# A change to a kernel

A Trainium2 kernel in raw Bass. Each change is traced through the code before it is run; then its result is given, and at the end why.

## The inputs

From the reference program:

~~~python
D_MODEL = 1024
BATCH = 1
SEQ = 1024
DEPTH = 1
MIX_WIDTH = D_MODEL
CONV_WIDTH = MIX_WIDTH // 2
CONV_GROUPS = 8
CONV_GROUP_DIM = CONV_WIDTH // CONV_GROUPS
CONV_K = 3
SB_WIDTH = MIX_WIDTH - CONV_WIDTH
SB_HEADS = 8
SB_HEAD_DIM = SB_WIDTH // SB_HEADS
Q_BLOCK = 128
PROJ_WIDTH = 3 * CONV_WIDTH + 3 * SB_WIDTH
N_GROUPS = 4
EXPERTS_PER_GROUP = 8
N_EXPERTS = N_GROUPS * EXPERTS_PER_GROUP
TOP_K = 2
D_EXPERT = D_MODEL // 2
DISPATCH_BLOCK = 256
EPS = 1e-6
kernel_name = "hymba_conv_stickbreak_hiermoe"
_drawn_inputs = setup_inputs
def setup_inputs(seed: int = 0) -> dict:
    key = jax.random.key(seed)
    ks = jax.random.split(key, 20)
    f32 = jnp.float32
    nrm = lambda k, shape, s: jax.random.normal(k, shape, f32) * s
    gain = lambda k, shape: 1.0 + 0.02 * jax.random.normal(k, shape, f32)
    return {
        "x": jax.random.normal(ks[0], (BATCH, SEQ, D_MODEL), f32),
        "norm_mix_w": gain(ks[1], (DEPTH, D_MODEL)),
        "w_in": nrm(ks[2], (DEPTH, D_MODEL, PROJ_WIDTH), D_MODEL ** -0.5),
        "conv_w": nrm(ks[3], (DEPTH, CONV_K, CONV_WIDTH), CONV_K ** -0.5),
        "q_norm_w": gain(ks[4], (DEPTH, SB_HEAD_DIM)),
        "k_norm_w": gain(ks[5], (DEPTH, SB_HEAD_DIM)),
        "group_norm_conv_w": gain(ks[6], (DEPTH, CONV_GROUPS, CONV_GROUP_DIM)),
        "group_norm_attn_w": gain(ks[7], (DEPTH, SB_HEADS, SB_HEAD_DIM)),
        "w_out": nrm(ks[8], (DEPTH, MIX_WIDTH, D_MODEL), MIX_WIDTH ** -0.5),
        "norm_ffn_w": gain(ks[9], (DEPTH, D_MODEL)),
        "w_group": nrm(ks[10], (DEPTH, D_MODEL, N_GROUPS), D_MODEL ** -0.5),
        "b_group": nrm(ks[11], (DEPTH, N_GROUPS), 0.01),
        "w_expert": nrm(ks[12], (DEPTH, D_MODEL, N_EXPERTS), D_MODEL ** -0.5),
        "b_expert": nrm(ks[13], (DEPTH, N_EXPERTS), 0.01),
        "w1": nrm(ks[14], (DEPTH, N_EXPERTS, D_MODEL, D_EXPERT), D_MODEL ** -0.5),
        "w3": nrm(ks[15], (DEPTH, N_EXPERTS, D_MODEL, D_EXPERT), D_MODEL ** -0.5),
        "w2": nrm(ks[16], (DEPTH, N_EXPERTS, D_EXPERT, D_MODEL), D_EXPERT ** -0.5),
    }
def setup_inputs(seed=0):
    import zlib
    import numpy as np
    out = dict(_drawn_inputs(seed))
    spreads = {}
    factors = {'q_norm_w': 4.857,
     'k_norm_w': 4.541,
     'group_norm_conv_w': 3.256,
     'group_norm_attn_w': 3.355,
     'norm_ffn_w': 3.024,
     'b_group': 6.345,
     'b_expert': 5.432}
    for name, (base, spread) in spreads.items():
        noise = np.random.default_rng([zlib.crc32(name.encode()), seed]).standard_normal(out[name].shape)
        drawn = base * np.exp(spread * noise) if base else spread * noise
        out[name] = __import__('jax').numpy.asarray(drawn.astype(out[name].dtype))
    for name, factor in factors.items():
        out[name] = (out[name] * factor).astype(out[name].dtype)
    return out
~~~

## The kernel

This version passes the check below. Parts that the changes do not touch are left out, as marked.

~~~python
from contextlib import ExitStack
import concourse.bass as bass
from concourse import mybir
F32 = mybir.dt.float32
F32R = mybir.dt.float32r
BF16 = mybir.dt.bfloat16
I32 = mybir.dt.int32
U32 = mybir.dt.uint32
ALU = mybir.AluOpType
ACT = mybir.ActivationFunctionType
AX = mybir.AxisListType
P = 128
BANK = 512
EPS = 1e-6
MASKED = -1e30
KIB = 1024
CHUNKS = (("k", 0), ("q", 0), ("c", 0), ("h", 0),
          ("k", 1), ("q", 1), ("b", 0), ("c", 1),
          ("k", 2), ("q", 2), ("h", 1), ("b", 1),
          ("k", 3), ("q", 3), ("c", 2), ("h", 2),
# ... lines 21 to 28 stand in the diff
    S, D = x.shape[1], x.shape[2]
    KT = D // P
    NT = S // P
    CW = conv_w.shape[2]
    CB = CW // P
    TAPS = conv_w.shape[1]
    HD = q_norm_w.shape[1]
    NCH = w_in.shape[2] // CW
    HALVES = S // BANK
    NG = w_group.shape[2]
    NE = w_expert.shape[2]
    EPG = NE // NG
    F = w1.shape[3]
    FT = F // P
    PAIRS = 2 * S
    NBLK = S // P
    OVER = PAIRS // P - 1
    LOG = NG + NE
    assert D == S == KT * P and CW == 4 * P and NCH == 6 and HALVES == 2 and F == BANK
# ... lines 48 to 54 left out
    xn2_rows = nc.dram_tensor("xn2_rows", (S, D), F32, kind="Internal").ap()
    y_rows = nc.dram_tensor("y_rows", (PAIRS, D), F32, kind="Internal").ap()
    with ExitStack() as ctx:
        sem = lambda name: ctx.enter_context(nc.semaphore(name))
        ps_t = ctx.enter_context(nc.psum_tensor("ps", [P, 8, BANK], F32))
        ps = ps_t[:]
        psf = ps.rearrange("p a b -> p (a b)")
# ... lines 62 to 65 left out
        def at(name, kib, shape, dt=F32):
# ... lines 67 to 71 left out
            assert name not in names and kib * KIB + size <= ROOM, name
            names.add(name)
            return nc.alloc_sbuf_tensor_at(name, shape, dt, offset=int(base + kib * KIB))[:]
        xnT_hi = at("xnT_hi", 0, [P, KT, S], F32R)
        xnT_lo = at("xnT_lo", 32, [P, KT, S], F32R)
# ... lines 77 to 87 left out
        q_hi = [at(f"q_hi{i}", 80 + 16 * i, [P, S], F32R) for i in range(2)]
        q_lo = [at(f"q_lo{i}", 84 + 16 * i, [P, S], F32R) for i in range(2)]
        k_hi = [at(f"k_hi{i}", 88 + 16 * i, [P, S], F32R) for i in range(2)]
        k_sq = [at(f"k_sq{i}", 88 + 16 * i, [P, S]) for i in range(2)]
        k_lo = [at(f"k_lo{i}", 92 + 16 * i, [P, S], F32R) for i in range(2)]
        k_new = [at(f"k_new{i}", 92 + 16 * i, [P, S]) for i in range(2)]
        soft = [at(f"soft{i}", 112 + 4 * i, [P, S]) for i in range(2)]
        kept = [at(f"kept{i}", 120 + 4 * i, [P, S]) for i in range(2)]
        y_mix = at("y_mix", 128, [P, 2 * CB, S])
        probsT = [at(f"probsT{i}", 160 + 4 * i, [P, NT, P]) for i in range(2)]
        u = at("u", 184, [P, S + TAPS - 1])
        conv_sq = at("conv_sq", 188.125, [P, S])
        q_sq = at("q_sq", 192.125, [P, S])
# ... lines 101 to 107 left out
        last_sq = at("last_sq", 112, [P, S])
        g2b = at("g2b", 160, [P, D])
        x2 = at("x2", 164.5, [P, NT, D])
        W1 = [at(f"W1_{i}", kib, [P, KT, F]) for i, kib in enumerate((112, 16))]
        W3 = [at(f"W3_{i}", kib, [P, KT, F]) for i, kib in enumerate((96, 32))]
        W2 = [at(f"W2_{i}", kib, [P, FT, D]) for i, kib in enumerate((0, 48))]
        small = [int(196.5 * KIB)]
        def keep(name, shape, dt=F32):
# ... lines 116 to 120 left out
            assert small[0] <= ROOM
            return at(name, kib, shape, dt)
        start_at = keep("start_at", [P, S])
        ident = start_at[:, S - P:S]
# ... lines 125 to 134 left out
        q_scale = [keep(f"q_scale{i}", [P, NT, 2]) for i in range(2)]
        q_minus = [keep(f"q_minus{i}", [P, NT, 2]) for i in range(2)]
# ... lines 137 to 184 left out
        scored = sem("scored")
        kept_made = sem("kept_made")
        z_read = sem("z_read")
        multiplied = sem("multiplied")
        weighed = sem("weighed")
        turned = sem("turned")
        turned_read = sem("turned_read")
        valued = sem("valued")
        out_read = sem("out_read")
        w_out_in = [sem(f"w_out_in{j}") for j in range(CB)]
        w_out_hi_made = sem("w_out_hi_made")
        router_in = sem("router_in")
# ... lines 197 to 223 stand in the diff
                    z_done += [z_done[-1] + 1, z_done[-1] + 3]
                if p:
                    sum_rows[p] = len(z_done)
                    for _ in joint_rows[p]:
# ... lines 228 to 234 stand in the diff
        row_gain = lambda r: gain_conv[:, r:r + 1] if r < CB else gain_attn[:, r - CB:r - CB + 1]
        rows_before = {1: 0, 2: 2, 3: 4}
        conv_done = {0: 1, 1: 2, 2: 3, 3: 4}
        chunk_of = {c: i for i, c in enumerate(CHUNKS)}
        with nc.Block(no_gpsimd_drain=True) as block:
            @block.sync
            def _(sp):
# ... lines 242 to 247 left out
                def load_chunk(c):
                    kind, j = CHUNKS[c]
                    cols = slice(W_IN_BLOCK[kind] * CW + j * P, W_IN_BLOCK[kind] * CW + (j + 1) * P)
                    if c >= 2:
                        sp.wait_ge(filled, 2 * (c - 1))
                    sp.dma_start(w_raw[c % 2], w_in_v[:, :, cols]).then_inc(w_landed[c % 2], 16)
                load_chunk(0)
                load_chunk(1)
                for m in range(2, NT):
                    sp.wait_ge(x_scaled, m - 1)
                    sp.dma_start(xt[m % 2], xv[m]).then_inc(x_landed[m % 2], 16)
                    if m == 2:
                        for h in range(2):
                            rows = slice(h * HD, (h + 1) * HD)
# ... lines 262 to 281 left out
            def _(pool):
                pool.memset(start_at, 0.0).then_inc(consts_made, 1)
                pool.memset(same_head, 0.0).then_inc(consts_made, 1)
                for b in range(2):
                    pool.memset(soft[b][:, S - 1:S], 0.0).then_inc(soft_ends, 1)
# ... lines 287 to 289 left out
                pool.affine_select(out=ident, in_=ident, compare_op=ALU.not_equal, fill=1.0, base=0,
                                   pattern=[[-1, P]], channel_multiplier=1).then_inc(consts_made, 1)
                pool.wait_ge(consts_made, 5)
                pool.memset(same_head[0:HD, 0:HD], 1.0).then_inc(consts_made, 1)
                pool.wait_ge(consts_made, 6)
                pool.memset(same_head[HD:P, HD:P], 1.0).then_inc(consts_made, 1)
# ... lines 296 to 304 left out
                for p in range(NPAIR):
# ... lines 306 to 313 left out
            def _(pe):
                def turn_x(m):
# ... lines 316 to 319 left out
                    for k in range(KT):
                        t = pe.transpose(psf[:, b * D + k * P:b * D + (k + 1) * P], xn[b][:, k:D:KT], ident)
                    t.then_inc(x_turned, 1)
                def make_v(m):
# ... lines 324 to 326 left out
                    rows = slice(m * P, (m + 1) * P)
                    o = ps[:, 4 + m % 2]
                    for k in range(KT):
# ... lines 330 to 333 left out
                        mm = pe.matmul(o, xnT_lo[:, k, rows], wv_hi[:, k], start=False, stop=(k == KT - 1))
                    mm.then_inc(v_filled, 1)
                def project(first, last):
                    for i in range(first, last):
                        g, (k, term) = i // TICKS, divmod(i % TICKS, 3)
                        c, h = divmod(g, 2)
                        if i % TICKS == 0:
# ... lines 341 to 344 left out
                            elif g >= 2:
                                pe.wait_ge(bank_read[g % 2], g // 2)
                        w = (w_hi, w_hi, w_lo)[term][c % 2][:, k]
                        r = (xnT_hi, xnT_lo, xnT_hi)[term][:, k, h * BANK:(h + 1) * BANK]
                        mm = pe.matmul(ps[:, group_bank(g)], w, r, start=(i % TICKS == 0), stop=(i % TICKS == TICKS - 1))
                        if i % TICKS == TICKS - 1:
                            mm.then_inc(filled, 1)
                def sums_of_qk(r):
                    use = sum_qk[r]
                    pe.wait_ge(q_squared, 2 * r + 2)
                    if r:
                        pe.wait_ge(z_read, z_done[use - 2])
                    for m in range(NT):
                        mm = pe.matmul(Z(use, 0)[:, 2 * m:2 * m + 2], q_sq[:, m * P:(m + 1) * P], same_head[:, 0:P:HD], start=True, stop=True)
                    mm.then_inc(sums_made, 1)
                    pe.wait_ge(k_squared, 2 * r + 2)
                    if r:
                        pe.wait_ge(z_read, z_done[use - 1])
                    for h in range(2):
                        pe.matmul(Z(use + 1, h), same_head, k_sq[r % 2][:, h * BANK:(h + 1) * BANK], start=True, stop=True).then_inc(sums_made, 1)
                def sums_of_rows(p):
                    for i, (row, sq) in enumerate(joint_rows[p]):
                        pe.wait_ge(rows_squared, rows_before[p] + i + 1)
                        pe.wait_ge(z_read, z_done[sum_rows[p] + i - 2])
# ... lines 369 to 381 stand in the diff
                                rows = slice(h * HD, (h + 1) * HD)
                                mm = pe.matmul(Z(z_first[n] + hf, h)[:, 0:c1 - c0], q2[qs][rows, cols], k2[ks][rows, c0:c1],
                                               start=(i == 0), stop=(i == 2))
# ... lines 385 to 409 stand in the diff
                for m in range(NT):
                    if m + 1 < NT:
                        turn_x(m + 1)
                    make_v(m)
                project(0, 5 * TICKS)
                sums_of_qk(0)
                project(5 * TICKS, PRE_GROUPS * TICKS)
# ... lines 417 to 423 stand in the diff
                        values(n - 1)
                    turn(n, 0)
                    project(ticks_by(n, 0), ticks_by(n, 1))
                    turn(n, 1)
                    if r == JOIN[p]:
                        if p + 1 < NPAIR:
                            sums_of_qk(p + 1)
# ... lines 431 to 433 left out
                values(UNITS - 1)
            @block.scalar
            def _(act):
                def table(i):
                    act.add_instruction(mybir.InstLoadActFuncSet(name=nc.get_next_instruction_name(), engine=act.engine, act_func_set_id=i, ins=[], outs=[]))
                def square_x(m):
# ... lines 440 to 443 left out
                    act.activation(rt[:, b:b + 1], ss[:, b:b + 1], ACT.Sqrt, bias=eps, scale=1.0 / D).then_inc(x_rooted, 1)
                def x_hi(m):
                    act.wait_ge(x_turned, m + 1)
                    act.activation(xnT_hi[:, :, m * P:(m + 1) * P], psf[:, m % 2 * D:(m % 2 + 1) * D].rearrange("p (k t) -> p k t", k=KT),
                                   ACT.Copy).then_inc(x_hi_made, 1)
                def v_out(m):
                    act.wait_ge(v_filled, m + 1)
                    act.activation(v[:, m], ps[:, 4 + m % 2], ACT.Copy).then_inc(v_read, 1)
                def take(g):
                    kind, j = CHUNKS[g // 2]
                    h, o = g % 2, ps[:, group_bank(g)]
                    half = slice(h * BANK, (h + 1) * BANK)
                    if kind not in ("k", "q"):
                        return
# ... lines 458 to 464 stand in the diff
                        if h == 0 and j:
                            act.wait_ge(k_scaled, j)
                        act.activation(q_sq[:, half], o, ACT.Square).then_inc(q_squared, 1)
                        act.activation(q_hi[j % 2][:, half], o, ACT.Copy).then_inc(q_hi_made, 1)
                def roots_of_qk(r):
                    n_sums = 3 * r + sum(2 * len(joint_rows[p]) for p in range(1, r - 1))
                    act.wait_ge(sums_made, n_sums + 1)
                    act.activation(q_log.rearrange("p t h -> p (t h)"), Z(sum_qk[r], 0)[:, 0:2 * NT], ACT.Ln, bias=eps, scale=1.0 / HD).then_inc(z_read, 1)
                    for h in range(2):
                        act.wait_ge(sums_made, n_sums + 2 + h)
                        act.activation(q_sq[:, h * BANK:(h + 1) * BANK], Z(sum_qk[r] + 1, h), ACT.Ln, bias=eps, scale=1.0 / HD).then_inc(z_read, 1)
                    act.wait_ge(z_read, z_done[sum_qk[r] + 1])
                    act.activation(q_scale[r % 2], q_log, ACT.Exp, scale=-0.5).then_inc(q_inverse, 1)
                    act.activation(q_sq, q_sq, ACT.Exp, scale=-0.5).then_inc(k_inverse, 1)
                def roots_of_rows(p):
                    n_sums = 3 * min(p + 2, NPAIR) + sum(2 * len(joint_rows[r]) for r in range(1, p))
                    for i, (row, sq) in enumerate(joint_rows[p]):
                        for h in range(2):
                            act.wait_ge(sums_made, n_sums + 2 * i + h + 1)
                            act.activation(sq[:, h * BANK:(h + 1) * BANK], Z(sum_rows[p] + i, h), ACT.Ln, bias=eps, scale=1.0 / HD).then_inc(z_read, 1)
                    act.wait_ge(z_read, z_done[sum_rows[p] + len(joint_rows[p]) - 1])
                    for i, (row, sq) in enumerate(joint_rows[p]):
                        act.activation(sq, sq, ACT.Exp, scale=-0.5).then_inc(rows_inverse, 1)
                def square_row(p, i):
                    row, sq = joint_rows[p][i]
# ... lines 490 to 496 stand in the diff
                    else:
                        for b in range(2):
# ... lines 499 to 525 stand in the diff
                    act.activation(y_mix[:, CB + i // 2, hf * BANK:(hf + 1) * BANK], ps[:, VB], ACT.Copy).then_inc(out_read, 1)
                act.wait_ge(consts_made, 7)
                square_x(0)
                square_x(1)
                for i in range(4):
                    act.wait_ge(wv_landed[i], 16)
                    act.activation(wv_hi[:, 2 * i:2 * i + 2], wv_raw[:, 2 * i:2 * i + 2], ACT.Copy).then_inc(wv_hi_made, 1)
# ... lines 533 to 539 left out
                v_out(NT - 2)
                v_out(NT - 1)
                for g in range(4):
                    take(g)
                table(6)
                roots_of_qk(0)
                table(2)
# ... lines 547 to 553 stand in the diff
                    if p and r in (2, 3):
                        square_row(p, r - 2)
                    if p == NPAIR - 1 and r == JOIN[p]:
                        square_row(p, 2)
                    for h in range(2):
# ... lines 559 to 566 stand in the diff
                            roots_of_qk(p + 1)
# ... lines 568 to 574 stand in the diff
                    b = m % 2
                    dve.wait_ge(x_rooted, m + 1)
                    dve.reciprocal(rr[:, b:b + 1], rt[:, b:b + 1]).then_inc(x_inverse, 1)
                    dve.wait_ge(x_inverse, m + 1)
                    if m >= 2:
                        dve.wait_ge(x_turned, m - 1)
                    dve.scalar_tensor_tensor(xn[b], xt[b], rr[:, b:b + 1], g1b, ALU.mult, ALU.mult).then_inc(x_scaled, 1)
                def x_lo(m):
                    dve.wait_ge(x_hi_made, m + 1)
                    cols = slice(m * P, (m + 1) * P)
                    dve.tensor_tensor(xnT_lo[:, :, cols], psf[:, m % 2 * D:(m % 2 + 1) * D].rearrange("p (k t) -> p k t", k=KT),
                                      xnT_hi[:, :, cols].bitcast(F32), ALU.subtract).then_inc(x_lo_made, 1)
                def v_weights_lo(i):
                    dve.wait_ge(wv_hi_made, i + 1)
                    ks = slice(2 * i, 2 * i + 2)
# ... lines 590 to 593 left out
                def take(g):
                    kind, j = CHUNKS[g // 2]
                    h, o = g % 2, ps[:, group_bank(g)]
                    half = slice(h * BANK, (h + 1) * BANK)
                    if kind == "k":
                        return
                    dve.wait_ge(filled, g + 1)
                    if kind == "q":
                        dve.wait_ge(q_hi_made, 2 * j + h + 1)
                        dve.tensor_tensor(q_lo[j % 2][:, half], o, q_hi[j % 2][:, half].bitcast(F32), ALU.subtract).then_inc(bank_read[g % 2], 1)
                    elif kind == "c":
                        if h == 0 and j:
                            dve.wait_ge(conv_step, 3 * j)
                        dve.tensor_copy(u[:, TAPS - 1 + h * BANK:TAPS - 1 + (h + 1) * BANK], o).then_inc(bank_read[g % 2], 1)
                    elif kind == "h":
                        c = chunk_of["c", j]
                        dve.wait_ge(bank_read[h], c + 1)
                        dst = u[:, TAPS - 1 + h * BANK:TAPS - 1 + (h + 1) * BANK]
                        dve.tensor_tensor(dst, o, dst, ALU.mult).then_inc(bank_read[g % 2], 1)
                        if h == 1:
                            for b in range(2):
                                dve.wait_ge(bank_read[b], g // 2 + 1)
                            dve.tensor_scalar(y_mix[:, j], u[:, 0:S], taps[:, 0, j:j + 1], None, ALU.mult).then_inc(conv_step, 1)
                            for tap in range(1, TAPS):
                                dve.wait_ge(conv_step, 3 * j + tap)
                                dve.scalar_tensor_tensor(y_mix[:, j], u[:, tap:tap + S], taps[:, tap, j:j + 1], y_mix[:, j],
                                                         ALU.mult, ALU.add).then_inc(conv_step, 1)
                    else:
                        dve.wait_ge(conv_step, 3 * j + 3)
                        dve.tensor_tensor(y_mix[:, j, half], o, y_mix[:, j, half], ALU.mult).then_inc(bank_read[g % 2], 1)
                def scale_keys(r):
                    dve.wait_ge(q_inverse, r + 1)
                    dve.tensor_scalar(q_minus[r % 2], q_scale[r % 2], -1.0, None, ALU.mult).then_inc(q_minus_made, 1)
                    dve.wait_ge(k_inverse, r + 1)
                    dve.scalar_tensor_tensor(k_new[r % 2], k_new[r % 2], k_gain, q_sq, ALU.mult, ALU.mult).then_inc(k_scaled, 1)
                def keys_lo(r):
                    dve.wait_ge(k_hi_made, r + 1)
                    dve.tensor_tensor(k_lo[r % 2], k_new[r % 2], k_hi[r % 2].bitcast(F32), ALU.subtract).then_inc(k_ready, 1)
                def scale_rows(p):
                    for i, (row, sq) in enumerate(joint_rows[p]):
# ... lines 634 to 649 stand in the diff
                scale_x(1)
                v_weights_lo(1)
                x_lo(0)
                v_weights_lo(2)
                v_weights_lo(3)
                x_lo(1)
                for m in range(2, NT):
# ... lines 657 to 663 left out
                dve.tensor_scalar(k_gain, k_gain, float(HD) ** -0.5, None, ALU.mult).then_inc(gain_made, 1)
                dve.wait_ge(gain_made, 1)
                dve.tensor_tensor(k_gain, k_gain, q_gain, ALU.mult).then_inc(gain_made, 1)
                dve.wait_ge(gain_made, 2)
                chunk_lo(2)
                for g in range(2, 4):
                    take(g)
                chunk_lo(3)
                take(4)
                scale_keys(0)
                take(5)
                keys_lo(0)
                take(6)
                chunk_lo(4)
                take(7)
                weigh(0, 0)
# ... lines 680 to 686 stand in the diff
                    for g in groups_in(n, 0):
                        take(g)
                    if r == JOIN[p] + 1 and p + 1 < NPAIR:
                        scale_keys(p + 1)
                    if n + 1 < UNITS:
                        weigh(n + 1, 0)
                    if r == JOIN[p] + 1 and p + 1 < NPAIR:
                        keys_lo(p + 1)
                    if n:
                        for g in groups_in(n - 1, 1):
                            if g % 2 and g // 2 + 2 < len(CHUNKS):
                                chunk_lo(g // 2 + 2)
                    if p and r == JOIN[p] + 1:
                        scale_rows(p)
                    if n + 1 < UNITS:
# ... lines 702 to 721 left out
        LAST = 2 * CB - 1
        with nc.Block(no_gpsimd_drain=True) as block:
# ... lines 724 to 747 left out
            def _(pe):
                def multiply(m, h, chunks):
                    o = ps[:, 2 * (m % 2) + h]
                    cols = slice(h * BANK, (h + 1) * BANK)
                    for c in chunks:
                        pe.matmul(o, yT_hi[m % 2][:, c], w_out_hi[:, c, cols], start=(c == 0), stop=False)
                        pe.matmul(o, yT_hi[m % 2][:, c], w_out_lo[:, c, cols], start=False, stop=False)
                        mm = pe.matmul(o, yT_lo[m % 2][:, c], w_out_hi[:, c, cols], start=False, stop=(c == LAST))
                    if c == LAST:
                        mm.then_inc(mixed, 1)
                def turn(m):
# ... lines 759 to 761 left out
                    for k in range(KT):
                        mm = pe.transpose(psf[:, 4 * BANK + k * P:4 * BANK + (k + 1) * P], xn2[m % 2][:, k:D:KT], ident)
                    mm.then_inc(xn2_turned, 1)
                def route(m):
# ... lines 766 to 768 left out
                    for k in range(KT):
                        mm = pe.matmul(ps[:, 6 + m % 2, 0:LOG], xn2T[m % 2][:, k], router_w[:, k], start=(k == 0), stop=(k == KT - 1))
                    mm.then_inc(logits_summed, 1)
                pe.wait_ge(y_lo_made, 1)
                for c in range(LAST):
                    if c == 3:
                        pe.wait_ge(s_n2["squared"], 1)
                        for h in range(2):
                            pe.matmul(ps[:, 4 + h], same_head, last_sq[:, h * BANK:(h + 1) * BANK], start=True, stop=True).then_inc(s_n2["summed"], 1)
# ... lines 778 to 796 left out
            def _(act):
                act.activation(last_sq, y_mix[:, LAST], ACT.Square).then_inc(s_n2["squared"], 1)
                act.add_instruction(mybir.InstLoadActFuncSet(name=nc.get_next_instruction_name(), engine=act.engine, act_func_set_id=6, ins=[], outs=[]))
                for h in range(2):
                    act.wait_ge(s_n2["summed"], h + 1)
                    act.activation(last_sq[:, h * BANK:(h + 1) * BANK], ps[:, 4 + h], ACT.Ln, bias=eps, scale=1.0 / HD).then_inc(s_n2["logged"], 1)
                act.wait_ge(s_n2["logged"], 2)
                act.activation(last_sq, last_sq, ACT.Exp, scale=-0.5).then_inc(s_n2["inverted"], 1)
                def turned_out(m):
# ... lines 806 to 808 left out
                    act.activation(xn2T[m % 2].rearrange("p k t -> p (k t)"), psf[:, 4 * BANK:6 * BANK], ACT.Copy).then_inc(xn2T_made, 1)
                def square(m):
# ... lines 811 to 817 left out
                    act.activation(rt[:, b:b + 1], ss[:, b:b + 1], ACT.Sqrt, bias=eps, scale=1.0 / D).then_inc(x2_rooted, 1)
# ... lines 819 to 824 left out
            def _(dve):
# ... lines 826 to 831 left out
                def add(m):
                    b = m % 2
                    for h in range(2):
                        dve.wait_ge(mixed, 2 * m + h + 1)
                        half = x2[:, m, h * BANK:(h + 1) * BANK]
                        dve.tensor_tensor(half, ps[:, 2 * b + h], half, ALU.add).then_inc(x2_made, 1)
# ... lines 838 to 840 left out
                    dve.scalar_tensor_tensor(xn2[b], x2[:, m], rr[:, b:b + 1], g2b, ALU.mult, ALU.mult).then_inc(xn2_made, 1)
                def bias(m):
                    dve.wait_ge(logits_summed, m + 1)
                    dve.tensor_tensor(logits[:, m], ps[:, 6 + m % 2, 0:LOG], router_b, ALU.add).then_inc(logits_made, 1)
                w_out_rest(0)
                dve.wait_ge(y_hi_made, 1)
                y_lo(0, slice(0, LAST))
# ... lines 848 to 850 left out
                dve.scalar_tensor_tensor(y_mix[:, LAST], y_mix[:, LAST], gain_attn[:, CB - 1:CB], last_sq, ALU.mult, ALU.mult).then_inc(s_n2["scaled"], 1)
                w_out_rest(7)
                dve.wait_ge(y_hi_made, 2)
                y_lo(1, slice(0, LAST))
                for m in range(2):
                    dve.wait_ge(y_hi_made, m + 3)
                    y_lo(m, slice(LAST, LAST + 1))
# ... lines 858 to 860 left out
                for m in range(NT):
                    add(m)
                    if m + 2 < NT:
                        dve.wait_ge(y_hi_made, m + 5)
                        y_lo(m + 2, slice(0, 2 * CB))
# ... lines 866 to 869 left out
        def place(name, shape, dt=F32):
# ... lines 871 to 875 left out
            assert room[0] <= 164.5 * KIB
# ... lines 877 to 882 left out
        before = place("before", [P, P], BF16)
# ... lines 884 to 927 left out
        with nc.Block(no_gpsimd_drain=True) as block:
# ... lines 929 to 953 left out
            def _(pe):
                pe.wait_ge(iotas, 7)
                pe.wait_ge(choosing, 28)
                for m in range(NT):
                    pe.matmul(ps[:, 0, m * NE:(m + 1) * NE], before, chosen[:, m], start=True, stop=(m == 0))
                    for j in range(m):
                        pe.matmul(ps[:, 0, m * NE:(m + 1) * NE], ones, chosen[:, j], start=False, stop=(j == m - 1))
                for j in range(NT):
                    mm = pe.matmul(ps[:, 1, 0:NE], ones, chosen[:, j], start=(j == 0), stop=(j == NT - 1))
                mm.then_inc(counted, 1)
                for n in range(PAIRS // P):
                    pe.wait_ge(hot, 2 * n + 2)
                    pe.matmul(ps[:, 2, 0:COLS], of_slot[n % NOH], of_column[n % NOH],
                              start=(n == 0), stop=(n == PAIRS // P - 1)).then_inc(table_step, 1)
                pe.wait_ge(listed, 1)
                pe.matmul(ps[0:1, 3, 0:P], over_col, ident, start=True, stop=True).then_inc(table_step, 1)
            @block.vector
            def _(dve):
                done = [0]
                def link(ins):
                    done[0] += 1
                    ins.then_inc(choosing, 1)
# ... lines 976 to 978 left out
                def first_max(src, n, tmp, largest, index):
                    link(dve.tensor_tensor(tmp, src, wide(largest, n), ALU.is_equal))
                    link(dve.scalar_tensor_tensor(tmp, tmp, -float(COLS), tall(n), ALU.mult, ALU.add))
# ... lines 982 to 989 left out
                link(dve.tensor_tensor(picked, logits[:, :, NG:].rearrange("p m (g e) -> p m g e", e=EPG),
                                       of_group.unsqueeze(3).to_broadcast([P, NT, NG, EPG]), ALU.mult))
# ... lines 992 to 995 left out
                link(dve.scalar_tensor_tensor(sel[1], of_choice, MASKED, sel[0], ALU.mult, ALU.add))
# ... lines 997 to 1001 left out
                for k in range(2):
                    link(dve.scalar_tensor_tensor(expert[k], which[0], float(EPG), which[1 + k], ALU.mult, ALU.add))
# ... lines 1004 to 1006 left out
                link(dve.scalar_tensor_tensor(gate[0], e_diff, 1.0, p_group, ALU.add, ALU.mult))
                link(dve.reciprocal(gate[0], gate[0]))
                link(dve.tensor_tensor(gate[1], gate[0], e_diff, ALU.mult))
                dve.wait_ge(counted, 1)
                for k in range(2):
                    link(dve.tensor_tensor(ranked, ps[:, 0, 0:NT * NE].rearrange("p (m e) -> p m e", e=NE), of_expert[k], ALU.mult))
# ... lines 1013 to 1016 left out
                    link(dve.scalar_tensor_tensor(column[k], column[k], float(NE), expert[k], ALU.mult, ALU.add))
                    link(dve.tensor_scalar(part_i, rank_i, P - 1, None, ALU.bitwise_and))
                    link(dve.tensor_copy(slot[k], part_i))
                for n in range(PAIRS // P):
# ... lines 1021 to 1024 left out
                    dve.tensor_scalar(of_column[n % NOH], iota, column[k][:, m:m + 1], pair_code[k][:, m:m + 1],
                                      ALU.is_equal, ALU.mult).then_inc(hot, 1)
                link(dve.tensor_tensor(over, ps[:, 1, 0:NE].unsqueeze(1).to_broadcast([P, NBLK - 1, NE]), past, ALU.is_gt))
                flags = over.rearrange("p b e -> p (b e)")
                link(dve.tensor_tensor_scan(over_at, flags, flags, 0.0, ALU.add, ALU.max))
                link(dve.scalar_tensor_tensor(over_sel, over_at, iota_p1, flags, ALU.is_equal, ALU.mult))
                link(dve.tensor_tensor(over_sel, over_sel, iota[:, NE:COLS], ALU.mult))
# ... lines 1032 to 1034 left out
                tab = ps[:, 2, 0:COLS]
                link(dve.tensor_scalar(unused, tab, 0.0, 4.0 * PAIRS, ALU.is_equal, ALU.mult))
# ... lines 1037 to 1040 left out
                link(dve.tensor_copy(over_list, ps[0:1, 3, 0:OVER + 1]))
# ... lines 1042 to 1055 left out
        assert KT * F == FT * D
# ... lines 1057 to 1064 left out
        def pe_turn_x(pe, s, n, b, rounds):
            pe.wait_ge(s["gathered"][b], 16 * rounds)
            pe.wait_ge(s["xT_made"], n)
            for k in range(KT):
                mm = pe.transpose(psf[:, k * P:(k + 1) * P], xg[b][:, k:D:KT], ident)
            mm.then_inc(s["turned"], 1)
        def pe_product(pe, s, start, xs_hi, xs_lo, out, per_piece, last):
            for p in range(PIECES):
                pe.wait_ge(s["lo_made"], start + p + 1)
                for j in range(D // BANK):
                    k = p * per_piece + (j if per_piece > 1 else 0)
                    cols = slice(j * BANK, (j + 1) * BANK)
                    o = out[0] if per_piece > 1 else out[j]
                    pe.matmul(o, xs_hi[:, k], e_hi[:, p, cols], start=(k == 0), stop=False)
                    pe.matmul(o, xs_lo[:, k], e_hi[:, p, cols], start=False, stop=False)
                    mm = pe.matmul(o, xs_hi[:, k], e_lo[:, p, cols], start=False, stop=(k == last))
                mm.then_inc(s["freed"], 1)
        def pe_gate(pe, s, n, start):
            pe.wait_ge(s["xT_made"], n + 1)
            pe.wait_ge(s["silu"], n)
            pe_product(pe, s, start, xT_hi, xT_lo, [ps[:, 2]], 2, KT - 1)
        def pe_up(pe, s, n, start):
            pe.wait_ge(s["hidden"], n)
            pe_product(pe, s, start, xT_hi, xT_lo, [ps[:, 3]], 2, KT - 1)
        def pe_turn_hid(pe, s, n):
            pe.wait_ge(s["hidden"], n + 1)
            pe.wait_ge(s["hidT_made"], n)
            for k in range(FT):
                mm = pe.transpose(ps[:, 4, k * P:(k + 1) * P], hid[:, k:F:FT], ident)
            mm.then_inc(s["hid_turned"], 1)
        def pe_down(pe, s, n, start):
            pe.wait_ge(s["hidT_made"], n + 1)
            pe.wait_ge(s["y_made"], n)
            pe_product(pe, s, start, hidT_hi, hidT_lo, [ps[:, 5], ps[:, 6]], 1, FT - 1)
# ... lines 1099 to 1108 left out
        def act_xT(act, s, n):
            act.wait_ge(s["turned"], n + 1)
            act.activation(xT_hi.rearrange("p k t -> p (k t)"), psf[:, 0:D], ACT.Copy).then_inc(s["xT_hi_made"], 1)
        def dve_xT(dve, s, n):
            dve.wait_ge(s["xT_hi_made"], n + 1)
            dve.tensor_tensor(xT_lo.rearrange("p k t -> p (k t)"), psf[:, 0:D], xT_hi.rearrange("p k t -> p (k t)"),
                              ALU.subtract).then_inc(s["xT_made"], 1)
        def act_silu(act, s, n, gate_start):
            act.wait_ge(s["freed"], used(gate_start + PIECES))
            act.wait_ge(s["hidden"], n)
            act.activation(act_out, ps[:, 2], ACT.Silu).then_inc(s["silu"], 1)
        def act_y(act, s, n, b, rounds, down_start):
            act.wait_ge(s["freed"], used(down_start + PIECES))
            act.wait_ge(s["scattered"][b], 16 * rounds)
            act.activation(y[b], psf[:, 5 * BANK:7 * BANK], ACT.Copy).then_inc(s["y_made"], 1)
        def dve_hid(dve, s, n, up_start):
# ... lines 1125 to 1127 left out
            dve.tensor_tensor(hid, ps[:, 3], act_out, ALU.mult).then_inc(s["hidden"], 1)
        def dve_hidT(dve, s, n):
            dve.wait_ge(s["hid_turned"], n + 1)
            dve.tensor_copy(hidT_hi.rearrange("p k t -> p (k t)"), ps[:, 4]).then_inc(s["hidT_hi_made"], 1)
            dve.wait_ge(s["hidT_hi_made"], n + 1)
            dve.tensor_tensor(hidT_lo.rearrange("p k t -> p (k t)"), ps[:, 4], hidT_hi.rearrange("p k t -> p (k t)"),
# ... lines 1134 to 1139 left out
        def pool_gather_start(pool, s, b, indexed):
            pool.wait_ge(s["indexed"], indexed)
            start_step(pool)
            pool.indirect_dma_start(out=xg[b], out_offset=None, in_=xn2_rows,
                                    in_offset=bass.IndirectOffsetOnAxis(ap=idx_token[b].bitcast(U32), axis=0),
                                    bounds_check=S - 1, oob_is_err=False).then_inc(s["gathered"][b], 16)
# ... lines 1146 to 1272 left out
        with nc.Block(no_gpsimd_drain=True) as block:
# ... lines 1274 to 1281 left out
            def _(sp):
                def body(n):
                    e = column_of(sp, n) % NE
                    for j, (w, wv) in enumerate(((W1, w1_v), (W3, w3_v), (W2, w2_v))):
# ... lines 1286 to 1338 left out
        with nc.Block(no_gpsimd_drain=True) as block:
# ... lines 1340 to 1344 left out
            def _(dve):
                for m in range(NT):
                    dve.wait_ge(y_back[m], 16)
                    for k in range(2):
                        if k:
                            dve.wait_ge(combined, 2 * m + 1)
                        dve.scalar_tensor_tensor(x2[:, m], yy[m][:, k], gate[k][:, m:m + 1], x2[:, m],
                                                 ALU.mult, ALU.add).then_inc(combined, 1)
# ... lines 1353 to 1362 left out
def build(nc, shapes):
# ... lines 1364 to 1366 left out
    for i, (shape, dtype) in enumerate(_OUTS):
# ... lines 1368 to 1378 left out
~~~

## The check

Each version is built for the chip and then run in the instruction-level simulator with its race detector on. The run must end, and the outputs must be finite and agree with the reference within bounds. A version can fail by a data race, a semaphore race, a deadlock, NaN or inf, wrong values, a read of memory that it has not written, or a refusal by the build. The simulator fills memory that was never written with NaN and refuses most reads of bytes that still belong to an earlier tile.

## Change 1, to the kernel above

~~~diff
--- before.py
+++ after.py
@@ -21,8 +21,9 @@
           ("b", 2), ("c", 3), ("h", 3), ("b", 3))
 W_IN_BLOCK = {"b": 0, "c": 1, "h": 2, "q": 3, "k": 4, "v": 5}
 PRE = 4
-SHARE = ((8, 16),) * 8
-SHARE_LAST = ((24, 24),) * 4 + ((0, 0),) * 4
+TURNS = ((7,), (6,), (5,), (4,), (3, 2), (1, 0))
+SHARE = ((12, 20),) * 6
+SHARE_LAST = ((24, 24),) * 4 + ((0, 0),) * 2
 def hymba_moe_layer(nc, x, norm_mix_w, w_in, conv_w, q_norm_w, k_norm_w, group_norm_conv_w,
                     group_norm_attn_w, w_out, norm_ffn_w, w_group, b_group, w_expert, b_expert,
                     w1, w3, w2, out):
@@ -197,27 +198,35 @@
         expert_w = [[sem(f"expert_w{m}_{i}") for m in (1, 3, 2)] for i in range(2)]
         TICKS = 3 * KT
         NPAIR = CB
-        UNITS = NPAIR * NT
+        NU = len(TURNS)
+        UNITS = NPAIR * NU
+        assert sum(TURNS, ()) == tuple(range(NT - 1, -1, -1)) and all(t < 4 for tiles in TURNS for t in tiles[1:])
         PRE_GROUPS = 2 * PRE
         def share(n):
-            return (SHARE if n < UNITS - NT else SHARE_LAST)[n % NT]
+            return (SHARE if n < UNITS - NU else SHARE_LAST)[n % NU]
         def ticks_by(n, part):
             return PRE_GROUPS * TICKS + sum(sum(share(m)) for m in range(n)) + sum(share(n)[:part])
         def groups_in(n, part):
             return range(ticks_by(n, part) // TICKS, ticks_by(n, part + 1) // TICKS)
         assert ticks_by(UNITS - 1, 2) == 2 * len(CHUNKS) * TICKS
         group_bank = lambda g: 6 + g % 2 if g < PRE_GROUPS else 7
-        JOIN = (4, 4, 4, 5)
-        tile_of = lambda n: NT - 1 - n % NT
-        length = lambda n: (tile_of(n) + 1) * P
-        halves = lambda n: (length(n) + BANK - 1) // BANK
+        JOIN = (3, 3, 3, 4)
+        tiles_of = lambda n: TURNS[n % NU]
+        length = lambda t: (t + 1) * P
+        halves = lambda n: 2
+        def parts(n):
+            tiles = tiles_of(n)
+            if len(tiles) == 1:
+                t = tiles[0]
+                return ((t, 0, BANK, S - length(t), 0), (t, BANK, length(t), S - length(t) + BANK, 4))
+            return ((tiles[0], 0, length(tiles[0]), S - length(tiles[0]), 0), (tiles[1], 0, length(tiles[1]), S - BANK - length(tiles[1]), 4))
         joint_rows = {1: ((CB + 0, y_mix[:, 2 * CB - 1]), (0, conv_sq)), 2: ((CB + 1, y_mix[:, 2 * CB - 1]), (1, conv_sq)),
                       3: ((CB + 2, k_new[0]), (2, conv_sq), (3, q_sq))}
         z_first, z_before, sum_qk, sum_rows, z_done = {}, {}, {0: 0}, {}, [1, 3]
         for n in range(UNITS):
             z_first[n], z_before[n] = len(z_done), z_done[-1]
             z_done += [z_done[-1] + 2 * halves(n)] * halves(n)
-            p, r = divmod(n - 1, NT)
+            p, r = divmod(n - 1, NU)
             if n and r == JOIN[p]:
                 if p + 1 < NPAIR:
                     sum_qk[p + 1] = len(z_done)
@@ -228,7 +237,8 @@
                         z_done.append(z_done[-1] + 2)
         Z = lambda use, h: ps[:, 2 * h + use % 2]
         z_reads = lambda n, h: z_before[n] + (h + 1) * halves(n)
-        assert all(z_first[n] % 2 == 0 for n in range(UNITS) if halves(n) == 2)
+        assert all(z_first[n] % 2 == 0 for n in range(UNITS) if len(tiles_of(n)) == 1)
+        scans = lambda n, h: sum(2 * len(tiles_of(m)) for m in range(n)) + h * len(tiles_of(n))
         th = lambda n, h: sum(2 * halves(m) for m in range(n)) + h * halves(n)
         TB = lambda g: ps[:, 4 + g % 2]
         VB = 6
@@ -369,13 +379,12 @@
                         for h in range(2):
                             pe.matmul(Z(sum_rows[p] + i, h), same_head, sq[:, h * BANK:(h + 1) * BANK], start=True, stop=True).then_inc(sums_made, 1)
                 def scores(n):
-                    p, t = n // NT, tile_of(n)
-                    cols = slice(t * P, (t + 1) * P)
-                    if n % NT == 0:
+                    p = n // NU
+                    if n % NU == 0:
                         pe.wait_ge(k_ready, p + 1)
                     q2, k2 = (q_hi[p % 2], q_lo[p % 2]), (k_hi[p % 2], k_lo[p % 2])
-                    for hf in range(halves(n)):
-                        c0, c1 = hf * BANK, min((hf + 1) * BANK, length(n))
+                    for hf, (t, c0, c1, at0, j0) in enumerate(parts(n)):
+                        cols = slice(t * P, (t + 1) * P)
                         pe.wait_ge(z_read, z_done[z_first[n] + hf - 2])
                         for i, (qs, ks) in enumerate(((0, 0), (0, 1), (1, 0))):
                             for h in range(2):
@@ -385,25 +394,26 @@
                     mm.then_inc(scored, 1)
                 def turn(n, h):
                     pe.wait_ge(weighed, 2 * n + h + 1)
-                    for hf in range(halves(n)):
+                    for hf, (t, c0, c1, at0, j0) in enumerate(parts(n)):
                         g = th(n, h) + hf
                         if g >= 2:
                             pe.wait_ge(turned_read, g - 1)
-                        for j in range(4 * hf, min(4 * hf + 4, length(n) // P)):
-                            mm = pe.transpose(TB(g)[:, (j % 4) * P:(j % 4 + 1) * P], soft[h][:, S - length(n) + j * P:S - length(n) + (j + 1) * P], ident)
+                        for j in range((c1 - c0) // P):
+                            mm = pe.transpose(TB(g)[:, j * P:(j + 1) * P], soft[h][:, at0 + j * P:at0 + (j + 1) * P], ident)
                         mm.then_inc(turned, 1)
                 def values(n):
-                    p, t = n // NT, tile_of(n)
+                    p, r = divmod(n, NU)
                     pe.wait_ge(turned_read, th(n + 1, 0))
                     if n == 0:
                         pe.wait_ge(bank_read[0], PRE)
-                    elif n % 4 == 0:
-                        pe.wait_ge(out_read, n // 4)
-                    for j in range(t + 1):
-                        for h in range(2):
-                            head = slice((2 * p + h) * HD, (2 * p + h + 1) * HD)
-                            mm = pe.matmul(ps[h * HD:(h + 1) * HD, VB, (t % 4) * P:(t % 4 + 1) * P], v[:, j, head], probsT[h][:, j, :],
-                                           start=(j == 0), stop=(j == t))
+                    elif r in (0, 4):
+                        pe.wait_ge(out_read, 2 * p + r // 4)
+                    for i, t in enumerate(tiles_of(n)):
+                        for j in range(t + 1):
+                            for h in range(2):
+                                head = slice((2 * p + h) * HD, (2 * p + h + 1) * HD)
+                                mm = pe.matmul(ps[h * HD:(h + 1) * HD, VB, (t % 4) * P:(t % 4 + 1) * P], v[:, j, head], probsT[h][:, 4 * i + j, :],
+                                               start=(j == 0), stop=(j == t))
                     mm.then_inc(valued, 1)
                 pe.wait_ge(consts_made, 7)
                 turn_x(0)
@@ -417,7 +427,7 @@
                 pe.wait_ge(v_read, NT)
                 scores(0)
                 for n in range(UNITS):
-                    p, r = divmod(n, NT)
+                    p, r = divmod(n, NU)
                     if n + 1 < UNITS:
                         scores(n + 1)
                     if n:
@@ -458,7 +468,7 @@
                     act.wait_ge(filled, g + 1)
                     if kind == "k":
                         if h == 0 and j >= 2:
-                            act.wait_ge(scored, NT * (j - 1))
+                            act.wait_ge(scored, NU * (j - 1))
                         act.activation(k_sq[j % 2][:, half], o, ACT.Square).then_inc(k_squared, 1)
                         act.activation(k_new[j % 2][:, half], o, ACT.Copy).then_inc(bank_read[g % 2], 1)
                     else:
@@ -490,7 +500,7 @@
                     if rows_before[p]:
                         act.wait_ge(rows_scaled, rows_before[p])
                     if p == NPAIR - 1:
-                        act.wait_ge(scored, NT * p)
+                        act.wait_ge(scored, NU * p)
                         act.wait_ge(k_scaled, NPAIR)
                     if row >= CB:
                         act.wait_ge(out_read, 2 * (row - CB) + 2)
@@ -499,27 +509,31 @@
                             act.wait_ge(bank_read[b], chunk_of["b", row] + 1)
                     act.activation(sq, y_mix[:, row], ACT.Square).then_inc(rows_squared, 1)
                 def open_unit(n, h):
-                    p, t, L = n // NT, tile_of(n), length(n)
+                    p, tiles = n // NU, tiles_of(n)
                     act.wait_ge(scored, n + 1)
-                    if n % NT == 0:
+                    if n % NU == 0:
                         act.wait_ge(q_minus_made, p + 1)
                     if n:
                         act.wait_ge(turned, th(n - 1, h) + halves(n - 1))
-                    up, down = q_scale[p % 2][:, t, h:h + 1], q_minus[p % 2][:, t, h:h + 1]
-                    b = 2 * h + z_first[n] % 2
-                    z = psf[:, b * BANK:b * BANK + L]
-                    act.activation(kept[h][:, S - L:], z, ACT.Sigmoid, scale=down).then_inc(kept_made, 1)
-                    act.activation(soft[h][:, S - L:S - 1], z[:, 0:L - 1], ACT.Sigmoid, scale=up).then_inc(z_read, halves(n))
+                    for i, t in enumerate(tiles):
+                        end, L = S - i * BANK, length(t)
+                        b = 2 * h + (z_first[n] + i) % 2
+                        act.activation(kept[h][:, end - L:end], psf[:, b * BANK:b * BANK + L], ACT.Sigmoid,
+                                       scale=q_minus[p % 2][:, t, h:h + 1]).then_inc(kept_made, 1)
+                    for i, t in enumerate(tiles):
+                        end, L = S - i * BANK, length(t)
+                        b = 2 * h + (z_first[n] + i) % 2
+                        act.activation(soft[h][:, end - L:end - 1], psf[:, b * BANK:b * BANK + L - 1], ACT.Sigmoid,
+                                       scale=q_scale[p % 2][:, t, h:h + 1]).then_inc(z_read, 2 // len(tiles))
                 def take_turned(n, h):
-                    for hf in range(halves(n)):
+                    for hf, (t, c0, c1, at0, j0) in enumerate(parts(n)):
                         act.wait_ge(turned, th(n, h) + hf + 1)
                         if hf == 0 and n:
                             act.wait_ge(valued, n)
-                        k0, k1 = 4 * hf, min(4 * hf + 4, length(n) // P)
-                        act.activation(probsT[h][:, k0:k1, :], TB(th(n, h) + hf)[:, 0:(k1 - k0) * P].rearrange("p (k t) -> p k t", t=P),
+                        act.activation(probsT[h][:, j0:j0 + (c1 - c0) // P, :], TB(th(n, h) + hf)[:, 0:c1 - c0].rearrange("p (k t) -> p k t", t=P),
                                        ACT.Copy).then_inc(turned_read, 1)
                 def take_values(i):
-                    act.wait_ge(valued, 4 * i + 4)
+                    act.wait_ge(valued, i // 2 * NU + (4, NU)[i % 2])
                     if i == 2 * (NPAIR - 1):
                         act.wait_ge(rows_scaled, rows_before[NPAIR - 1])
                     hf = 1 - i % 2
@@ -547,7 +561,7 @@
                 for h in range(2):
                     open_unit(0, h)
                 for n in range(UNITS):
-                    p, r = divmod(n, NT)
+                    p, r = divmod(n, NU)
                     if n:
                         for g in groups_in(n - 1, 1):
                             take(g)
@@ -559,8 +573,11 @@
                         take_turned(n, h)
                         if n + 1 < UNITS:
                             open_unit(n + 1, h)
-                    if n and n % 4 == 0:
-                        take_values(n // 4 - 1)
+                        if h == 0:
+                            for g in groups_in(n, 0):
+                                take(g)
+                    if n and r in (0, 4):
+                        take_values(2 * p + r // 4 - 1)
                     if r == JOIN[p]:
                         table(6)
                         if p + 1 < NPAIR:
@@ -568,7 +585,7 @@
                         if p:
                             roots_of_rows(p)
                         table(2)
-                take_values(UNITS // 4 - 1)
+                take_values(2 * NPAIR - 1)
             @block.vector
             def _(dve):
                 def scale_x(m):
@@ -634,16 +651,22 @@
                         dve.wait_ge(rows_inverse, rows_before[p] + i + 1)
                         dve.scalar_tensor_tensor(y_mix[:, row], y_mix[:, row], row_gain(row), sq, ALU.mult, ALU.mult).then_inc(rows_scaled, 1)
                 def weigh(n, h):
-                    L = length(n)
-                    s, k, one = soft[h][:, S - L:], kept[h][:, S - L:], start_at[:, S - L:]
+                    tiles = tiles_of(n)
                     if n == 0:
                         dve.wait_ge(soft_ends, 2)
-                    dve.wait_ge(kept_made, 2 * n + h + 1)
-                    back = k[:, ::-1]
-                    dve.tensor_tensor_scan(back, back, one[:, ::-1], 0.0, ALU.mult, ALU.max).then_inc(multiplied, 1)
-                    dve.wait_ge(multiplied, 2 * n + h + 1)
+                    for i, t in enumerate(tiles):
+                        end, L = S - i * BANK, length(t)
+                        dve.wait_ge(kept_made, scans(n, h) + i + 1)
+                        back = kept[h][:, end - L:end][:, ::-1]
+                        dve.tensor_tensor_scan(back, back, start_at[:, S - L:][:, ::-1], 0.0, ALU.mult, ALU.max).then_inc(multiplied, 1)
+                    dve.wait_ge(multiplied, scans(n, h) + len(tiles))
                     dve.wait_ge(z_read, z_reads(n, h))
-                    dve.tensor_tensor(s[:, :L - 1], s[:, :L - 1], k[:, 1:], ALU.mult).then_inc(weighed, 1)
+                    if len(tiles) == 2:
+                        dve.memset(soft[h][:, S - BANK - 1:S - BANK], 0.0)
+                    for i, t in enumerate(tiles):
+                        end, L = S - i * BANK, length(t)
+                        ins = dve.tensor_tensor(soft[h][:, end - L:end - 1], soft[h][:, end - L:end - 1], kept[h][:, end - L + 1:end], ALU.mult)
+                    ins.then_inc(weighed, 1)
                 dve.wait_ge(g1_in, 16)
                 scale_x(0)
                 v_weights_lo(0)
@@ -680,7 +703,7 @@
                 chunk_lo(5)
                 weigh(0, 1)
                 for n in range(UNITS):
-                    p, r = divmod(n, NT)
+                    p, r = divmod(n, NU)
                     if n:
                         for g in groups_in(n - 1, 1):
                             take(g)
~~~

### Trace

1. The hunks, in order.
 - `TURNS`, `SHARE`, `SHARE_LAST`: six units per head pair instead of eight. The last two hold tiles (3,2) and (1,0).
 - `NU`, `UNITS`, `JOIN`, `tiles_of`, `length(t)`, `halves`=2, `parts`: new schedule constants and slices.
 - `scans`, and the even-`z_first` assert limited to single tiles.
 - PE `scores`, `turn`, `values`: banks 0-3, 4/5 and 6; semaphores `scored`, `turned`, `valued`.
 - ACT `take` and `square_row`: `scored` thresholds now use NU.
 - ACT `open_unit`, `take_turned`, `take_values`, plus an added `take` of `groups_in(n, 0)`: `kept`, `soft`, `probsT`, `y_mix`.
 - DVE `weigh`: scans and products per tile, and a new `memset` of column 511 of `soft[h]`.

2. Tick totals. 18 units × 32 = 576, and the last pair has 4 × 48 = 192, so 768. With PRE_GROUPS × TICKS = 192 that makes 960 = 2 × 20 × 24. The tick assert holds. UNITS = 24. The TURNS assert also holds: the tuples join to 7..0, and the second tiles are 2 and 0.

3. Where groups end. Unit 0 covers ticks 192-204-224 and unit 1 covers 224-236-256. Unit 2 covers 256-268-288. Group 8 (tick 216) ends in unit 0 part 1, group 9 (240) in unit 1 part 1, group 10 (264) in unit 2 part 0, and group 11 (288) in unit 2 part 1. Groups 12, 13, 14 and 15 end in unit 3 part 1, unit 4 part 1, unit 5 part 0 and unit 5 part 1. The pattern repeats every six units. Every odd group falls in part 1, so the DVE's `chunk_lo(g // 2 + 2)`, fed only from part 1, misses no chunk.

4. Group 10 is a q group ending in part 0. Does anyone read it before PE needs bank 7 again in the same `project` call? ACT at n=2 runs `take_turned(2,0)`, `open_unit(3,0)`, then the new `take(10)`. The first needs `turn(2,0)`, the second `scores(4-1)`, and PE issues both ahead of that projection. DVE at n=2 reaches `take(10)` with `weigh(2,1)` already issued in n=1. It waits for `q_hi_made`, which ACT supplies. No engine waits on `turn(2,1)` first, so there is no cycle. Groups 18 and 26 repeat this at n=8 and n=14. The exact wait of `project` at a group start is in left-out lines.

5. Groups crossing in part 1: group 8 ends at tick 216 and group 9 starts before 224. ACT takes 8 at the start of n=1, after `take_turned(0,1)` and `open_unit(1,1)`; PE issued their producers (`turn(0,1)`, `scores(1)`) earlier. DVE takes group 12 at n=4, ahead of `scale_keys(1)` and `keys_lo(1)`. This runs through.

6. Join. At n=3 `sums_of_qk(1)` needs `q_squared` 4 and `k_squared` 4. ACT takes 11 at the start of n=3, 8 at n=1 and 9 at n=2. DVE scales keys at n=4 and `scores(6)` is issued in PE unit 5. The pool code that makes `k_hi` is left out. In both versions PE can reach `filled` = 14 while DVE stands in `keys_lo(1)`.

7. Z uses: `z_first[0]` = 2, and unit 4 has 10 and 11. `sum_qk[1]` = 12, `z_first[5]` = 14, `z_first[6]` = 16. Pairs 1 and 2 add two qk uses and two row uses. The odd three row uses of pair 3 follow unit 23, so single tiles always start even. A unit adds 4 to `z_read`: a single tile gives 2 per head, and two tiles give 2 × (2//2) per head. `z_reads(n,h)` asks for `z_before` + 2 or + 4, which matches.

8. Bank pairing for (3,2): `scores` writes `Z(z_first + hf, h)`, bank 2h + (z_first+hf)%2. `open_unit` reads `b = 2 * h + (z_first[n] + i) % 2`, the same bank, at widths 512 and 384. For tile 7, parts of 512 and 512 fill adjacent banks and one read covers 1024. Both views agree.

9. `soft` and `kept` offsets: tile 3 uses columns 512-1023, tile 2 uses 128-511; tile 1 uses 768-1023, tile 0 uses 384-511. `parts` gives at0 = 512, 128 and 768, 384. `start_at[:, S - L:]` keeps the identity at the diagonal block of either tile. Scans stay inside each region, and the products end one column short.

10. Column 511 would hold an old probability at (3,2). ACT writes only 128-510 and 512-1022, and `dve.memset(soft[h][:, S - BANK - 1:S - BANK], 0.0)` supplies the zero. Could it hit column 511 while PE still transposes unit n-1? It stands behind `z_read`, whose ACT increment stands behind `turned` for n-1. That is closed.

11. The memset and the first product have no increment; only the last product posts `weighed`. Does PE's read follow all three? The Trainium skill's TensorE page gives VectorE a strict FIFO queue. Its VectorE page says the pipeline empties between operations, but warns that this is no fence for a same-engine read-after-write. No product reads the memset's column or the other product's output, so that warning has no case here. The remaining need is that the last product's completion covers earlier ones. The printed kernel relies on that for ACT: PE waits only on `z_read` though the `kept` activation also read the bank. For DVE this stays the least certain point.

12. Scan counts: unit 4 head 0 starts at 2·4 = 8, head 1 at 10, unit 5 at 12. ACT posts `kept_made` once per tile in that order. DVE waits for `scans + i + 1`, then for `multiplied` at `scans + len(tiles)` before the product reads `kept`. The self-wait therefore covers both scans.

13. Transposes: `th` advances 4 per unit. Both parts post one `turned`, and PE waits for `turned_read` g-1 before reusing bank 4 + g%2. `probsT` gets slots 0-3 from tile 3 and 4-6 from tile 2; `values` reads `4 * i + j`. For tile 4, slots 0-3 and 4 are written and 0..4 read. No unwritten slot is touched.

14. Bank 6: units r=0..3 fill tiles 7..4 and units 4, 5 fill tiles 3..0. `values(4)` waits `out_read` 1, given by `take_values(0)` at ACT n=4 (`valued` ≥ 4). `values(6)` waits 2, from `take_values(1)` at n=6 (`valued` ≥ 6). Pair 1 asks for 10 and 12; the last call asks 3·6+6 = 24. A `start=True` for tile 2 clears bits in the bank, but tile 3 has finished accumulating and, as the skill's PSUM page states, data stays.

15. Buffer reuse: k2 waits `scored` 6 and k3 waits 12, the ends of pairs 0 and 1. `q_sq` waits `k_scaled` j, met at n=4 and n=10.

16. Rows of pair 3: squares at n=20, 21, 22. The third needs `bank_read` 20, given when DVE takes group 39 at the start of n=22. `take_values(6)` precedes the roots at n=22, so `values(22)` gets `out_read` 7. DVE scales the rows at n=23. Nothing circular appears.

17. Weighing: no fault was found. The riskiest new access is column 511 of `soft`, zeroed by the memset and ordered before PE by the last product's `weighed` increment in a FIFO queue. The left-out pool and `project` waits leave some doubt. The forecast is a pass.

Verdict before the run: it passes the check (chance of passing: 82 in 100).

### Result

The version passed the check. It also gave the right result on a Trainium2 chip.

## Why change 1 passed

A near version deadlocked:

~~~text
DeadlockException: Deadlock detected!
simulate(): machine quiescent with 27 timeline(s) still parked — deadlock:
  core 0 I-1007: parked on SemWait { wait: SyncWait { sync_type: semaphore, id: 127, ant_name: Some("bank_read0"), wait_mode: sem_ge_imm, wait_value: Some(6), wait_reg: None }, receive_overhead_ns: 29 }
  core 0 I-176: parked on SemWait { wait: SyncWait { sync_type: semaphore, id: 126, ant_name: Some("filled"), wait_mode: sem_ge_imm, wait_value: Some(12), wait_reg: None }, receive_overhead_ns: 0 }
[cut]
~~~

From that version to this one:

~~~diff
--- before.py
+++ after.py
@@ -574,4 +574,7 @@
                         if n + 1 < UNITS:
                             open_unit(n + 1, h)
+                        if h == 0:
+                            for g in groups_in(n, 0):
+                                take(g)
                     if n and r in (0, 4):
                         take_values(2 * p + r // 4 - 1)
~~~

`SHARE = ((12, 20),) * 6` makes some groups end in part 0 of a unit. Group 10, the first half of chunk `("q", 1)`, ends at tick 264, while unit 2's part 0 covers 256 to 268. The DVE takes part 0 groups, but its q branch waits for `q_hi_made` at `2 * j + h + 1` = 3, which only ACT's `take` posts. The added ACT loop `for g in groups_in(n, 0): take(g)` supplies it. It stands after `take_turned(2, 0)` and `open_unit(3, 0)`, whose PE producers are issued before that projection.

Without those lines, `q_hi_made` stays at 2 and the DVE cannot post the read of group 10. That read would be the sixth increment of `bank_read0` (groups 0, 2, 4, 6, 8, 10). The message shows `bank_read0` waiting for 6, likely PE before group 11 overwrites bank 7; that wait's line is left out. `filled` waiting for 12 is group 11's fill, likely the load of chunk 7, whose `sp.wait_ge(filled, 2 * (c - 1))` asks for 12. ACT does not get as far as `take(11)`: `take_turned(2, 1)` comes first and needs `turn(2, 1)`, which PE issues only after that projection.

The old kernel needed no such loop: with (8, 16) every group ended at a unit's end, and its last pair's part 0 groups were c, h or b, which ACT's `take` skips. The rule, that a waited increment must be issued by some engine, comes from the code; the message shows the result.

The trace in hindsight. Step 4 decided it: group 10 ends in part 0, and ACT's new `take(10)` supplies `q_hi_made` before PE goes on. It did not say that omitting the loop would deadlock, and step 17 ranked column 511 as riskier.

Step 3 is false in "The pattern repeats every six units": units 18 to 21 use (24, 24) and each ends an even group in part 0 and an odd one in part 1; units 22 and 23 end none. Its conclusion on odd groups stands.

Step 4 rested on left-out lines for the start-of-group wait and the second `weigh`, step 6 for `k_hi`. The run settles that these do not deadlock here. The simulator and chip runs both came out right with step 11's single `weighed` increment, without proving a general completion rule.

To carry over. When the split of projection ticks between parts of a unit changes, list which groups now end in each part and check that every engine whose `take` handles that kind visits that part, before PE waits for the bank read.
